# A change to a kernel

A Trainium2 kernel in raw Bass. Each change is traced through the code before it is run; then its result is given, and at the end why.

## The inputs

From the reference program:

~~~python
D_MODEL = 1024
BATCH = 1
SEQ = 2048
DEPTH = 1
GRID_W = 64
NA_W = D_MODEL // 2
NA_HEAD_DIM = 64
NA_HEADS = NA_W // NA_HEAD_DIM
NA_KH = 8
NA_KW = 16
ML_W = D_MODEL // 2
ML_HEADS = 4
ML_HEAD_DIM = ML_W // ML_HEADS
MIX_W = NA_W + ML_W
ML_CHUNK = 64
CONV_W = 5
EPS = 1e-6
IN_SPLITS = (NA_W,) * 4 + (ML_W,) * 5 + (ML_HEADS,) * 4
IN_W = 4 * NA_W + 5 * ML_W + 4 * ML_HEADS
HEAD_DIM = 64
MIX_WIDTH = D_MODEL
FOURIER_WIDTH = MIX_WIDTH // 2
ATTN_WIDTH = MIX_WIDTH - FOURIER_WIDTH
N_FOURIER_GROUPS = FOURIER_WIDTH // HEAD_DIM
N_SLOTS = ATTN_WIDTH // HEAD_DIM
DILATED_CONFIGS = ((128, 1), (512, 4), (2048, 16))
N_CFG = len(DILATED_CONFIGS)
N_ATTN_HEADS = N_SLOTS * N_CFG
QKV_WIDTH = N_ATTN_HEADS * HEAD_DIM
IN_WIDTH = 2 * FOURIER_WIDTH + 3 * QKV_WIDTH + ATTN_WIDTH
SPLIT_POINTS = tuple(int(p) for p in np.cumsum([FOURIER_WIDTH, FOURIER_WIDTH, QKV_WIDTH, QKV_WIDTH, QKV_WIDTH]))
NORM_EPS = 1e-6
MASK_VALUE = -1e30
_drawn_inputs = setup_inputs
def setup_inputs(seed=0):
    out = dict(first_inputs(seed))
    for name, value in second_inputs(seed + 1).items():
        if name != "x":
            out[name + "_2"] = value
    return out
def setup_inputs(seed=0):
    import zlib
    import numpy as np
    out = dict(_drawn_inputs(seed))
    spreads = {}
    factors = {'b_ada': 3.652,
     'norm_w': 2.731,
     'conv_b': 8.0,
     'rpb': 8.0,
     'ml_norm_w': 3.635,
     'norm_w_2': 6.355,
     'q_norm_w_2': 8.0,
     'k_norm_w_2': 8.0}
    for name, (base, spread) in spreads.items():
        noise = np.random.default_rng([zlib.crc32(name.encode()), seed]).standard_normal(out[name].shape)
        drawn = base * np.exp(spread * noise) if base else spread * noise
        out[name] = __import__('jax').numpy.asarray(drawn.astype(out[name].dtype))
    for name, factor in factors.items():
        out[name] = (out[name] * factor).astype(out[name].dtype)
    return out
~~~

## The kernel

This version passes the check below. Parts that the changes do not touch are left out, as marked.

~~~python
from contextlib import ExitStack
import numpy as np
import concourse.bass as bass
from concourse import mybir
F32 = mybir.dt.float32
ALU = mybir.AluOpType
ACT = mybir.ActivationFunctionType
P = 128
T = 2048
D = 1024
KC = D // P
TB = 512
NTB = T // TB
NT = T // P
HALF = D // 2
EPS = 1e-6
BIG = 1e30
GRID_W = 64
# ... lines 19 to 22 left out
NDX = 2 * NA_KW - 1
PAIRS = HALF // P
ML_HEADS = HALF // P
RPB_PAD = 64
NA_TR = 4
NA_TC = 16
NA_RG = ROWS // NA_TR
NA_CG = GRID_W // NA_TC
NA_WW = 32
NA_WIN = (0, 8, 24, 32)
NA_KEYS = 3 * NA_TR * NA_WW
DILATIONS = (1, 4, 16)
N_CFG = len(DILATIONS)
QKV = N_CFG * HALF
def open_memory(nc, ctx, sems=None):
    def sb(name, shape, dt=F32):
        return ctx.enter_context(nc.sbuf_tensor(name, shape, dt))
    def ps(name, shape):
        return ctx.enter_context(nc.psum_tensor(name, shape, F32))
    def sem(name):
        made = ctx.enter_context(nc.semaphore(name))
        if sems is not None:
            sems.append(made)
        return made
    return sb, ps, sem
# ... lines 48 to 50 left out
def clear(nc, sems, first):
    ids = sorted(s.num for s in sems[[s.num for s in sems].index(first.num):])
    starts = [i for i in range(len(ids)) if i == 0 or ids[i] != ids[i - 1] + 1] + [len(ids)]
    with nc.Block() as block:
        @block.gpsimd
        def _(pool):
            for i, j in zip(starts, starts[1:]):
                pool.sem_clear(range(ids[i], ids[j - 1] + 1))
def modulate_and_norm(nc, t, hT):
    with ExitStack() as ctx:
        sems = []
        sb, ps, sem = open_memory(nc, ctx, sems)
# ... lines 63 to 65 left out
        ident = sb("ident0", [P, P])
# ... lines 67 to 74 left out
        one = sb("one0", [1, 1])
        mod = sb("mod", [P, 2 * KC])
        gain = sb("gain", [P, KC])
        epst = sb("eps0", [P, 1])
# ... lines 79 to 101 left out
        turned = sem("m_turned")
# ... lines 103 to 105 left out
        w_v = t["w_ada"].rearrange("a (k p) n -> p (a k) n", p=P)
        n_chunks = 3 * D // TB
        with nc.Block() as block:
            @block.sync
            def _(sp):
                sp.dma_start(c_col[:], t["c"].rearrange("a (k p) -> p (a k)", p=P), allow_slow_non_contiguous=True).then_inc(smalls, 16)
                sp.dma_start(b_col[:], t["b_ada"][:, 0:2 * D].rearrange("a (k p) -> p (a k)", p=P), allow_slow_non_contiguous=True).then_inc(smalls, 16)
                sp.dma_start(nw[:], t["norm_w"].rearrange("a (k p) -> p (a k)", p=P), allow_slow_non_contiguous=True).then_inc(smalls, 16)
                sp.dma_start(b_gate[:], t["b_ada"][0, 2 * D:3 * D].partition_broadcast(P)).then_inc(smalls, 16)
                sp.dma_start(ident[:], t["ident"]).then_inc(smalls, 16)
                for j in range(n_chunks):
                    need(sp, ada_used, j - 2)
                    sp.dma_start(ada[:, j % 3], w_v[:, :, j * TB:(j + 1) * TB]).then_inc(ada_in[j % 3], 16)
                need(sp, gate_out, 2)
                sp.dma_start(t["gate_row"], gate_b[0:1, :]).then_inc(gate_stored, 16)
                need(sp, gate_stored, 16)
            @block.scalar
            def _(act):
# ... lines 124 to 136 left out
                for g in range(NTB):
                    for k in range(0, KC, 2):
                        need(act, turned, 8 * g + k + 1)
                        nc.scalar.activation(hT[:, k, g * TB:(g + 1) * TB], ps_x[:, k % 4], ACT.Identity,
                                             bias=mod[:, k:k + 1], scale=gain[:, k:k + 1]).then_inc(out_act, 1)
# ... lines 142 to 171 left out
            def _(pe):
# ... lines 173 to 190 left out
                for g in range(NTB):
                    need(pe, scaled, 4 * g + 4)
                    for k in range(KC):
# ... lines 194 to 196 left out
                        for j in range(4):
                            last = nc.tensor.transpose(ps_x[:, k % 4, j * P:(j + 1) * P], xg[:, g, j, k * P:(k + 1) * P], ident[:])
                        last.then_inc(turned, 1)
# ... lines 200 to 352 stand in the diff
    heads = list(range(ML_HEADS))[::-1]
    with ExitStack() as ctx:
        sems = []
        sb, ps, sem = open_memory(nc, ctx, sems)
        NW = 5
        K_, Q_, Z_, V_, O_ = range(NW)
# ... lines 359 to 362 left out
        kT = sb("kT3", [P, T])
        qT = sb("qT3", [P, T])
        v1 = sb("v1", [P, NT, L])
        og = sb("og", [P, NT, P])
        state = sb("state", [P, NT, 2, L])
        rb = sb("rb", [P, 2, 2, TB])
        kw = sb("kw", [P, 2, 2, P])
        dm = sb("dm", [P, 2, 2, P])
        sd = sb("sd", [P, 2, 2, P])
        hbs = sb("hbs", [P, 2, 2, L])
        hn = sb("hn", [P, 2, 4, 2, L])
        ident = sb("ident3", [P, P])
        causal = sb("causal", [P, 2, P])
        small = sb("small3", [P, ML_HEADS, 18])
        vo_b = sb("vo_b", [P, 2, P])
        den = sb("den3", [P, 3, 4, 2])
        stats = sb("stats3", [P, NT, 6])
        mv = sb("mv3", [P, NT, 2])
# ... lines 381 to 387 stand in the diff
        small_out = sem("l_small_out")
        once = sem("l_once")
        w_in = [sem(f"l_w{i}") for i in range(NW)]
        rb_in = [sem("l_rb0"), sem("l_rb1")]
        proj = sem("l_proj")
# ... lines 393 to 422 left out
        w_v = t["w_in"].rearrange("a (k p) n -> p (a k) n", p=P)
        n_conv = 5
        NB = 4 * NW
        NA = 4 * V_
# ... lines 427 to 432 left out
        with nc.Block() as block:
            @block.sync
            def _(sp):
                def load(x, s):
                    if x > LAST:
                        return
                    if s == O_ and x == LAST:
                        sp.wait_ge(proj, NB * x + 4)
                    elif x > 0:
                        sp.wait_ge(proj, NB * (x - 1) + 4 * s + 4)
                    c0 = col[s] * HALF + heads[x] * P
                    sp.dma_start(weights(x, s), w_v[:, :, c0:c0 + P]).then_inc(w_in[s], 16)
                def fetch(x, b):
# ... lines 446 to 449 left out
                    sp.dma_start(rb[:, b % 2], t["r_rows"][:, h, b * TB:(b + 1) * TB].partition_broadcast(P)).then_inc(rb_in[b % 2], 16)
                def fetch_bias(x):
                    if x > LAST:
                        return
                    need(sp, out_dve, (NB - NA) * x)
                    h = heads[x]
# ... lines 456 to 470 stand in the diff
                    if x == 0:
                        for s in range(V_):
                            load(1, s)
                    if x < LAST:
# ... lines 475 to 477 left out
                    if x < LAST:
# ... lines 479 to 481 left out
                    fetch(x + 1, 0)
                    fetch(x + 1, 1)
# ... lines 484 to 489 stand in the diff
                    pool.wait_ge(rb_in[b % 2], 16 * (2 * x + b // 2 + 1))
                    view = rb[:, b % 2].rearrange("p d (c l) -> p d c l", l=P)
                    for dr in range(2):
                        nc.gpsimd.tensor_tensor(view[:, dr], view[:, dr], causal[:, dr].unsqueeze(1).broadcast_to([P, 4, P]), ALU.add).then_inc(masked, 1)
                def combine(x, b):
                    n = NTB * x + b
                    pool.wait_ge(divided, n + 1)
                    pool.wait_ge(o_ready, x + 1)
# ... lines 498 to 507 stand in the diff
                        mask(x, b)
                        if b >= 1:
                            combine(x, b - 1)
                    combine(x, NTB - 1)
            @block.tensor
            def _(pe):
                def project(x, m0, m1):
                    if x > LAST:
                        return
                    for m in range(m0, m1):
                        n, k = divmod(m, KC)
                        s = n // 4
                        if k == 0:
                            if n % 4 == 0:
                                pe.wait_ge(w_in[s], 16 * (x + 1))
# ... lines 523 to 567 left out
                def cross(x, c):
                    if c >= 2:
                        pe.wait_ge(cross_out, 2 * (NT * x + c - 1))
                    nc.tensor.matmul(bank[4 + c % 2][:, 0:2 * L], qT[:, c * P:(c + 1) * P], state[:, c].rearrange("p d l -> p (d l)"), start=True, stop=True).then_inc(crossed, 1)
# ... lines 572 to 577 left out
                def turn_out(x, b):
# ... lines 579 to 581 left out
                    else:
                        pe.wait_ge(h_out, NTB * x + b - 1)
                    for j in range(4):
                        last = nc.tensor.transpose(bank[2 + b % 2][:, j * P:(j + 1) * P], og[:, 4 * b + j], ident[:])
                    last.then_inc(h_turned, 1)
                pe.wait_ge(consts, 5 * 16)
# ... lines 588 to 595 stand in the diff
                    pe.wait_ge(k_ready, x + 1)
                    turn(x, 0)
# ... lines 598 to 620 left out
            def _(act):
                def evict(x, n):
                    if x > LAST:
                        return
                    s, tb = divmod(n, 4)
                    h = heads[x]
                    b = slice(tb * TB, (tb + 1) * TB)
                    act.wait_ge(proj, NB * x + n + 1)
                    if s == Z_:
                        nc.scalar.activation(mix[:, h, b], bank[n % 2][:], ACT.Silu, bias=small[:, h, 4:5]).then_inc(out_act, 1)
                    else:
                        if tb == 0:
                            need(act, conv, 2 * n_conv * (x - 1) + n_conv * (s + 1))
                        bc = 1 if s == K_ else 0
                        nc.scalar.activation(pre[:, s, 2 + b.start:2 + b.stop], bank[n % 2][:], ACT.Identity, bias=small[:, h, bc:bc + 1]).then_inc(out_act, 1)
                def weigh(x, i):
# ... lines 637 to 639 left out
                    for dr, c in ((0, i), (1, NT - 1 - i)):
                        nc.scalar.activation(kw[:, i % 2, dr], bank[2 + i % 2][:, dr * P:(dr + 1) * P], ACT.Identity,
                                             scale=gates[:, c, dr, 3, h:h + 1]).then_inc(k_weighed, 1)
                def exps(x, c):
                    h = heads[x]
                    act.wait_ge(masked, 2 * (NTB * x + c // 4 + 1))
                    need(act, scored, NT * x + max(c - 1, 0))
                    for dr in range(2):
                        last = nc.scalar.activation(dm[:, c % 2, dr], rb[:, (c // 4) % 2, dr, (c % 4) * P:(c % 4 + 1) * P], ACT.Exp, bias=gates[:, c, dr, 0, h:h + 1])
                    last.then_inc(decays, 1)
                def scale_cross(x, c):
                    h = heads[x]
                    act.wait_ge(crossed, NT * x + c + 1)
                    need(act, summed, NT * x + max(c - 1, 0))
# ... lines 654 to 662 stand in the diff
                    act.wait_ge(conv, n_conv * (2 * x + 1))
# ... lines 664 to 669 stand in the diff
                        weigh(x, i)
                        if i > 3 and i % 4 == 0:
                            evict(x + 1, i // 4 - 1)
# ... lines 673 to 682 left out
                    nc.scalar.activation(rs[:, 0], mv[:, :, 1], ACT.Sqrt, bias=epst[:, 0:1]).then_inc(rooted, 1)
# ... lines 684 to 686 left out
            def _(dve):
                def convolve(x, s, j):
# ... lines 689 to 692 left out
                    src = 1 if s == K_ else 0
# ... lines 694 to 702 left out
                def put(x, n):
# ... lines 704 to 713 left out
                    bias = vo_b[:, s - V_].unsqueeze(1).broadcast_to([P, 4, P])
# ... lines 715 to 747 left out
                def divide(x, g):
                    h = heads[x]
                    dve.wait_ge(summed, NT * x + 4 * g + 4)
                    raw = hn[:, g % 2, :, :, P]
# ... lines 752 to 759 left out
                    nc.vector.tensor_tensor(body, body, den[:, 2].rearrange("p c d -> p (c d)").unsqueeze(2).broadcast_to([P, 8, P]), ALU.mult).then_inc(divided, 1)
                def gate_out(x, b):
                    h = heads[x]
                    dve.wait_ge(h_turned, NTB * x + b + 1)
                    m = mix[:, h, b * TB:(b + 1) * TB]
                    nc.vector.scalar_tensor_tensor(out=m, in0=bank[2 + b % 2][:], scalar=small[:, h, 17:18], in1=m, op0=ALU.mult, op1=ALU.mult).then_inc(h_out, 1)
                def values(x):
# ... lines 767 to 770 left out
                    put(x, NA + 1)
                    convolve(x, Q_, 3)
                    convolve(x, Q_, 4)
                    for n in range(NA + 2, NB):
                        put(x, n)
                        if n == NA + 3:
# ... lines 777 to 784 stand in the diff
                for x in range(ML_HEADS):
                    h = heads[x]
# ... lines 787 to 810 left out
def grid_tables(sp, t, zero, zeroed, padded):
    flat = 2 * PAIRS * NDY * NDX
    pad = t["rpb_pad"]
    need(sp, zeroed, 1)
    sp.dma_start(pad[0:1, 0:RPB_PAD], zero[:]).then_inc(padded, 16)
    sp.dma_start(pad[0:1, RPB_PAD + flat:2 * RPB_PAD + flat], zero[:]).then_inc(padded, 16)
    sp.dma_start(pad[0:1, RPB_PAD:RPB_PAD + flat], t["rpb"].rearrange("a h y x -> a (h y x)")).then_inc(padded, 16)
# ... lines 818 to 823 left out
class GridTail:
    def __init__(self, nc, ctx, sems):
        sb, ps, sem = open_memory(nc, ctx, sems)
# ... lines 827 to 847 left out
    def scale(self, nc, dve, mix, g):
# ... lines 849 to 859 left out
    def scale_last(self, nc, dve, mix, bank):
        g = PAIRS - 1
        for c in range(NA_CG):
            dst = self.o.rearrange("p (r c x) -> p c r x", c=NA_CG, x=NA_TC)[:, c]
            src = bank[4 + c][:, :].rearrange("p (r x) -> p r x", x=NA_TC)[:, :, ::-1]
# ... lines 865 to 869 left out
def grid_attention(nc, t, hT, mix, shared, late):
# ... lines 871 to 883 left out
    with ExitStack() as ctx:
        sems = []
        sb, ps, sem = open_memory(nc, ctx, sems)
        K_, V_, Q_, Z_ = range(4)
# ... lines 888 to 891 left out
        kT = late.wo[:, 4:6].rearrange("p s n -> p (s n)")
# ... lines 893 to 896 left out
        inner = sb("inner1", [P, NA_CG, NA_KEYS])
# ... lines 898 to 903 left out
        ident = sb("ident_na", [P, P])
        small = sb("small1", [P, 4, PAIRS])
        bank = [ps(f"n{i}", [P, TB]) for i in range(8)]
        consts = sem("n_consts")
        once = sem("n_once")
        saved = sem("n_saved")
        w_in = [sem(f"n_w{i}") for i in range(4)]
        raw_in = sem("n_raw_in")
        tables = sem("n_tables")
        proj = sem("n_proj")
# ... lines 914 to 919 left out
        turned = sem("n_turned")
# ... lines 921 to 926 left out
        w_v = t["w_in"].rearrange("a (k p) n -> p (a k) n", p=P)
        scale = float(GRID_W) ** -0.5
        NU = NA_RG * NA_CG
        T_BANK = 4
        O_BANK = 7
# ... lines 932 to 987 left out
            def _(pool):
                pool.wait_ge(consts, 16 * 9)
                nc.gpsimd.tensor_scalar(small[:, 0], small[:, 0], -scale, None, ALU.mult).then_inc(once, 1)
                for g in range(PAIRS):
                    pool.wait_ge(raw_in, 16 * 2 * NA_CG * NA_TR * (g + 1))
                    for c in range(NA_CG):
                        by_y = edge[:, c].rearrange("p (r x y) -> p r y x", x=NA_WW, y=NA_TR)
                        shut = colm[:, c].unsqueeze(1).unsqueeze(1).broadcast_to([P, 3, NA_TR, NA_WW])
                        nc.gpsimd.tensor_tensor(by_y, shut, inner[:, c].rearrange("p (r y x) -> p r y x", x=NA_WW, y=NA_TR), ALU.subtract).then_inc(tables, 1)
                    for c in range(NA_CG):
                        pool.wait_ge(tables, 2 * NA_CG * g + c + 1)
                        hidden = rowm[:, :].rearrange("p (r y) -> p r y", y=NA_TR).unsqueeze(2).broadcast_to([P, 3, NA_WW, NA_TR])
                        nc.gpsimd.tensor_tensor(inner[:, c].rearrange("p (r x y) -> p r x y", x=NA_WW, y=NA_TR), edge[:, c].rearrange("p (r x y) -> p r x y", x=NA_WW, y=NA_TR), hidden, ALU.add).then_inc(tables, 1)
                pool.wait_ge(v_turned, 8 * PAIRS)
                late.widen(nc, pool)
# ... lines 1003 to 1231 left out
def project_first(nc, t, mix_na, shared, hT, late):
    x_src = t["x"][0].rearrange("(b p) d -> b p d", p=P)
    y_dst = t["x1"].rearrange("(b p) d -> b p d", p=P)
    ML = PAIRS
    h2 = P // 2
    with ExitStack() as ctx:
        sems = []
        sb, ps, sem = open_memory(nc, ctx, sems)
        NS = 4
# ... lines 1241 to 1250 left out
        epst = sb("a_eps", [P, 1])
        st = sb("a_st", [P, NT, 6])
        ident = sb("a_ident", [P, P])
        bank = [ps(f"a{i}", [P, TB]) for i in range(8)]
# ... lines 1255 to 1257 left out
        once = sem("a_once")
# ... lines 1259 to 1277 left out
        turned = sem("a_turned")
        out = sem("a_out")
        stored = [sem(f"a_stored{i}") for i in range(NS)]
# ... lines 1281 to 1551 left out
def project_second(nc, t, mix_f, mix_att, hT, w, late, tail):
    x_src = t["x1"].rearrange("(b p) d -> b p d", p=P)
    y_dst = t["out"][0].rearrange("(b p) d -> b p d", p=P)
    NX = 6
    NJ = NT // 2
    with ExitStack() as ctx:
        sems = []
        sb, ps, sem = open_memory(nc, ctx, sems)
# ... lines 1560 to 1564 left out
        bank = tail.bank
# ... lines 1566 to 1572 left out
        stored = [sem(f"z_stored{i}") for i in range(NX)]
# ... lines 1574 to 1584 left out
            def _(sp):
                def load(b):
                    sp.dma_start(y[b % NX], x_src[b]).then_inc(x_in[b % NX], 16)
                for b in range(NX):
                    load(b)
                for b in range(NT):
                    if b % 2 == 0:
                        sp.wait_ge(held, 7 * (b // 2) + 5)
                    else:
                        sp.wait_ge(held, 7 * (b // 2) + 7)
                        sp.wait_ge(joined, 3 * (b // 2) + 3)
                    sp.dma_start(y_dst[b], y[b % NX]).then_inc(stored[b % NX], 16)
                    if b + NX < NT:
                        sp.wait_ge(stored[b % NX], 16 * (b // NX + 1))
                        load(b + NX)
                for s in range(NX):
                    sp.wait_ge(stored[s], 16 * len(range(s, NT, NX)))
# ... lines 1602 to 1676 left out
            def _(act):
                tail.collect(nc, act, bank, PAIRS - 1)
                for j in range(NJ):
                    act.wait_ge(prod, done(j, 1))
                    need(act, held, 7 * (j - 4) + 4)
                    nc.scalar.copy(m1[:, j % 4], bank[bank_of(j, 1)][:]).then_inc(m1_out, 1)
# ... lines 1683 to 1741 left out
        sb, ps, sem = open_memory(nc, ctx, sems)
        self.hT = hT
# ... lines 1744 to 1747 left out
        self.raw, self.mixed = tiles[:, 0:4], tiles[:, 4:8]
# ... lines 1749 to 1758 left out
        sb, _, _ = open_memory(nc, ctx)
# ... lines 1760 to 1778 left out
        w_v = t["w_in_2"].rearrange("(k p) n -> p k n", p=P)
# ... lines 1780 to 1782 left out
        raw, mixed = self.raw, self.mixed
# ... lines 1784 to 1819 left out
        rows = lambda k0, b: [self.hT[:, k0 + k, (2 * j + b) * TB:(2 * j + b + 1) * TB] for k in range(h)]
# ... lines 1821 to 1842 left out
    def add(self, nc, dve, bank, n, j, i, dst=None):
# ... lines 1844 to 1880 left out
        sb, ps, sem = open_memory(nc, ctx, sems)
        U = T // (P // 2)
        self.rows = sb("mix_f", [P, PAIRS, T])
# ... lines 1884 to 1905 left out
        self.w_in = [sem("c_w0"), sem("c_w1")]
# ... lines 1907 to 1980 left out
def dilated_attention(nc, t, seven, late):
# ... lines 1982 to 1985 left out
    NA = PAIRS * N_CFG
# ... lines 1987 to 2004 left out
    with ExitStack() as ctx:
        sems = []
        sb, ps, sem = open_memory(nc, ctx, sems)
        seven.buffers(nc, ctx)
        kT = sb("kT6", [P, T])
# ... lines 2010 to 2018 left out
        bias = sb("bias6", [P, 2, N_CFG, wide])
        ident = sb("ident6", [P, P])
        ones = sb("ones6", [P, P])
        qk_w = sb("qk_w6", [P, 2, N_CFG * PAIRS])
        epst = sb("eps6", [P, 1])
# ... lines 2024 to 2026 left out
        bank = [ps(f"d{i}", [P, TB]) for i in range(8)]
        T_BANK, S_BANK, O_BANK = 4, 6, 7
        consts = sem("d_consts")
        once = sem("d_once")
        zeroed = sem("d_zeroed")
# ... lines 2032 to 2050 left out
        turned = sem("d_turned")
# ... lines 2052 to 2055 left out
        w_v = t["w_in_2"].rearrange("(k p) n -> p k n", p=P)
# ... lines 2057 to 2327 left out
                def project(n, j, i):
                    if n % 5 in (0, 2, 4) and j == 0 and i <= 4:
                        a = N_CFG * (n // 5) + n % 5 // 2
                        need(pe, biased, U * a - (BU if i <= 2 else 0))
                    seven.product(nc, pe, bank, n, j, i)
# ... lines 2333 to 2630 left out
        sb, ps, sem = open_memory(nc, ctx, sems)
# ... lines 2632 to 2637 left out
        self.bank = [ps(f"f{i}", [P, TB]) for i in range(8)]
# ... lines 2639 to 2683 left out
        for tb in range(NTB):
# ... lines 2685 to 2694 left out
        sems = []
        sb, ps, sem = open_memory(nc, ctx, sems)
# ... lines 2697 to 2706 left out
        one = sb("one5", [1, 1])
        bank = tail.bank
        consts = sem("f_consts")
        once = sem("f_once")
        w_in = [sem(f"f_w{i}") for i in range(2)]
        wd_in = sem("f_wd_in")
        trig_in = [sem(f"f_trig{i}") for i in range(NTR)]
        proj = sem("f_proj")
# ... lines 2715 to 2718 left out
        zeroed = sem("f_zeroed")
# ... lines 2720 to 2723 left out
        w_v = t["w_in_2"].rearrange("(k p) n -> p k n", p=P)
# ... lines 2725 to 2768 left out
            def _(pool):
                nc.gpsimd.memset(wd[:], 0.0).then_inc(once, 1)
                nc.gpsimd.memset(one[:], 1.0).then_inc(once, 1)
                nc.gpsimd.memset(ue[:], 0.0).then_inc(once, 1)
                late.factors_pool(nc, pool, last_pair)
                late.weights_pool(nc, pool, last_pair)
                for m in range(late.PIECES):
                    late.combine(nc, pool, last_pair, m, mix_att[:, last_pair, m * late.NQ:(m + 1) * late.NQ])
                pool.wait_ge(proj, 8 * PAIRS)
                tail.make(nc, pool, late)
# ... lines 2779 to 2862 left out
            def _(dve):
                late.lower_dve(nc, dve, last_pair)
                late.invert_dve(nc, dve, last_pair)
                dve.wait_ge(once, 3)
                for g in range(PAIRS):
                    dve.wait_ge(zeroed, g + 1)
                    nc.vector.memset(ue[:, 1, 0:1], 0.0).then_inc(folded, 1)
                    for i, op in enumerate((ALU.add, ALU.subtract)):
                        nc.vector.tensor_tensor(ue[:, i, 1:H], u[:, 2:M:2], u[:, T - 2:M:-2], op).then_inc(folded, 1)
                        nc.vector.tensor_tensor(ue[:, i, H:M], u[:, 1:M:2], u[:, T - 1:M:-2], op).then_inc(folded, 1)
                    dve.wait_ge(coef, 3 * g + 3)
                    if g < last_pair:
                        tail.join(nc, dve, bank, g)
                        dve.wait_ge(out_act, 8 * g + 8)
                        nc.vector.tensor_tensor(mix[:, g], u[:], mix[:, g], ALU.mult).then_inc(mixed, 1)
        clear(nc, sems, sems[0])
def shape_constants():
    idx = np.arange(P)
    ident = np.eye(P, dtype=np.float32)
    pick = np.zeros((P, 2, P), np.float32)
    pick[P - 1, 0] = 1.0
    pick[0, 1] = 1.0
    fresh = np.ones((1, T), np.float32)
# ... lines 2886 to 2910 left out
    scale = 1.0 / np.sqrt(T * half)
    chan = np.stack([np.kron(np.eye(2), np.cos(small)), np.kron(np.eye(2), np.sin(small))], axis=1) * scale
    alternate = np.where(np.arange(M) % 2, -1.0, 1.0).astype(np.float32)[None, :]
    return {"block_ones": block_ones, "alibi": alibi, "trig": trig, "chan_trig": chan.astype(np.float32),
            "alternate": alternate, "na_cols": na_cols, "na_rows": na_rows, "fold": np.concatenate([np.eye(half)] * 2).astype(np.float32),
            "grid_ones": np.stack([block_ones, 1 - block_ones], axis=1), "ident": ident, "pick": pick, "fresh": fresh, "causal": causal}
def build(nc, t):
    with ExitStack() as ctx:
        sb, _, _ = open_memory(nc, ctx)
        hT = sb("hT", [P, KC, T])
        modulate_and_norm(nc, t, hT)
# ... lines 2922 to 2933 stand in the diff
            grid_attention(nc, t, hT, mix_na, mix_ml, grid_tail)
            project_first(nc, t, mix_na, mix_ml, hT, grid_tail)
            clear(nc, sems, sems[0])
        sems = []
        seven = SevenProducts(nc, ctx, sems, hT)
        late = Combine(nc, ctx, sems)
        dilated_attention(nc, t, seven, late)
        with ExitStack() as inner:
            tail_sems = []
            tail = FourierTail(nc, inner, hT, seven.room, tail_sems)
            fourier(nc, t, hT, late.rows, seven.room[:, 0:4], seven.w, late, tail)
            project_second(nc, t, late.rows, seven.room[:, 0:4], hT, seven.w, late, tail)
            clear(nc, tail_sems, tail_sems[0])
        clear(nc, sems, sems[0])
# ... lines 2948 to 2974 left out
~~~

## The check

Each version is built for the chip and then run in the instruction-level simulator with its race detector on. The run must end, and the outputs must be finite and agree with the reference within bounds. A version can fail by a data race, a semaphore race, a deadlock, NaN or inf, wrong values, a read of memory that it has not written, or a refusal by the build. The simulator fills memory that was never written with NaN and refuses most reads of bytes that still belong to an earlier tile.

## Change 1, to the kernel above

~~~diff
--- before.py
+++ after.py
@@ -200,153 +200,7 @@
                 for j in range(4, n_chunks):
                     modulation(j)
         clear(nc, sems, sems[0])
-def gate_rows(nc, t, hT, gates, decay):
-    with ExitStack() as ctx:
-        sems = []
-        sb, ps, sem = open_memory(nc, ctx, sems)
-        wg = sb("wg", [P, KC, P])
-        bg = sb("bg", [P, 1])
-        ident = sb("ident1", [P, P])
-        pick = sb("pick", [P, 2, P])
-        raw = sb("graw", [P, T])
-        gi = sb("gi", [36, T])
-        gf = sb("gf", [36, T])
-        la = sb("la", [36, T])
-        lf = sb("lf", [36, T])
-        fresh = sb("fresh", [36, T])
-        bsum = sb("bsum", [36, T])
-        m = sb("mrun", [36, T])
-        r = sb("rrow", [36, T])
-        m_prev = sb("m_prev", [36, NT])
-        rn = fresh
-        quant = [sb("quant0", [P, T]), sb("quant1", [P, T])]
-        one = sb("one1", [P, 1])
-        pg = ps("pg", [P, 4, TB])
-        pq = ps("pq", [P, 2, TB])
-        pd = ps("pd", [P, 2, TB])
-        zero = sb("rpb_zero", [1, RPB_PAD])
-        zeroed = sem("g_zeroed")
-        padded = sem("g_padded")
-        cleared = sem("g_cleared")
-        loaded = sem("g_loaded")
-        proj = sem("g_proj")
-        raw_out = sem("g_raw_out")
-        d = sem("g_dve")
-        a = sem("g_act")
-        rows_act = sem("g_rows_act")
-        rows_out = sem("g_rows_dve")
-        turned = sem("g_turned")
-        cols_out = sem("g_cols")
-        picked = sem("g_picked")
-        stored = sem("g_stored")
-        col0 = 9 * HALF
-        w_v = t["w_in"].rearrange("a (k p) n -> p (a k) n", p=P)
-        with nc.Block() as block:
-            @block.sync
-            def _(sp):
-                sp.dma_start(ident[:], t["ident"]).then_inc(loaded, 16)
-                sp.dma_start(pick[:], t["pick"]).then_inc(loaded, 16)
-                sp.dma_start(fresh[:], t["fresh"][0, :].partition_broadcast(36)).then_inc(loaded, 16)
-                sp.wait_ge(cleared, 2)
-                for q in range(4):
-                    n = ML_HEADS
-                    sp.dma_start(wg[:, :, 32 * q:32 * q + n], w_v[:, :, col0 + n * q:col0 + n * q + n]).then_inc(loaded, 16)
-                    sp.dma_start(bg[32 * q:32 * q + n, 0:1], t["b_in"][0, col0 + n * q:col0 + n * q + n].unsqueeze(1)).then_inc(loaded, 16)
-                grid_tables(sp, t, zero, zeroed, padded)
-                sp.wait_ge(rows_out, 2)
-                for i in range(2):
-                    sp.dma_start(t["r_rows"][i], rn[32 * i:32 * i + ML_HEADS, :]).then_inc(stored, 16)
-                sp.wait_ge(stored, 32)
-                sp.wait_ge(padded, 48)
-            @block.gpsimd
-            def _(pool):
-                nc.gpsimd.memset(wg[:], 0.0).then_inc(cleared, 1)
-                nc.gpsimd.memset(bg[:], 0.0).then_inc(cleared, 1)
-                nc.gpsimd.memset(zero[:], 0.0).then_inc(zeroed, 1)
-                nc.gpsimd.memset(gi[:], 0.0).then_inc(cleared, 1)
-                nc.gpsimd.memset(gf[:], 0.0).then_inc(cleared, 1)
-                nc.gpsimd.memset(quant[0][:], 0.0).then_inc(cleared, 1)
-                nc.gpsimd.memset(quant[1][:], 0.0).then_inc(cleared, 1)
-                nc.gpsimd.memset(one[:], 1.0).then_inc(cleared, 1)
-                nc.gpsimd.memset(m_prev[:], 0.0).then_inc(cleared, 1)
-            @block.tensor
-            def _(pe):
-                pe.wait_ge(loaded, 11 * 16)
-                for tb in range(NTB):
-                    for k in range(KC):
-                        last = nc.tensor.matmul(pg[:, tb], wg[:, k], hT[:, k, tb * TB:(tb + 1) * TB], start=(k == 0), stop=(k == KC - 1))
-                    last.then_inc(proj, 1)
-                pe.wait_ge(rows_out, 4)
-                pe.wait_ge(rows_act, 6)
-                for n in range(2 * NT // 4):
-                    if n >= 2:
-                        pe.wait_ge(cols_out, n - 1)
-                    for j in range(4):
-                        dr, c = divmod(4 * n + j, NT)
-                        last = nc.tensor.transpose(pq[:, n % 2, j * P:(j + 1) * P], quant[dr][:, c * P:(c + 1) * P], ident[:])
-                    last.then_inc(turned, 1)
-                pe.wait_ge(cols_out, 2 * NT // 4)
-                for dr in range(2):
-                    nc.tensor.matmul(pd[:, dr, 0:NT * ML_HEADS], pick[:, dr], gates[:, :, dr, 1, :], start=True, stop=True).then_inc(picked, 1)
-            @block.scalar
-            def _(act):
-                act.wait_ge(loaded, 11 * 16)
-                act.wait_ge(cleared, 8)
-                for tb in range(NTB):
-                    act.wait_ge(proj, tb + 1)
-                    nc.scalar.activation(raw[:, tb * TB:(tb + 1) * TB], pg[:, tb], ACT.Identity, bias=bg[:, 0:1]).then_inc(raw_out, 1)
-                act.wait_ge(d, 4)
-                nc.scalar.activation(la[:], gf[:], ACT.Abs).then_inc(a, 1)
-                act.wait_ge(a, 1)
-                nc.scalar.activation(la[:], la[:], ACT.Exp, scale=-1.0).then_inc(a, 1)
-                act.wait_ge(a, 2)
-                nc.scalar.activation(la[:], la[:], ACT.Ln, bias=one[0:36, 0:1]).then_inc(a, 1)
-                act.wait_ge(d, 12)
-                for dr in range(2):
-                    way = slice(None) if dr == 0 else slice(None, None, -1)
-                    rows = slice(32 * dr, 32 * dr + ML_HEADS)
-                    q = quant[dr]
-                    nc.scalar.activation(q[32:36, :][:, way], la[rows, :], ACT.Exp).then_inc(rows_act, 1)
-                    nc.scalar.activation(q[64:68, :][:, way], m[rows, :], ACT.Exp, scale=-1.0).then_inc(rows_act, 1)
-                    nc.scalar.activation(q[96:100, :][:, way], lf[rows, :], ACT.Exp).then_inc(rows_act, 1)
-            @block.vector
-            def _(dve):
-                dve.wait_ge(cleared, 8)
-                dve.wait_ge(raw_out, NTB)
-                n = ML_HEADS
-                nc.vector.tensor_copy(gi[0:n, :], raw[0:n, :]).then_inc(d, 1)
-                nc.vector.tensor_copy(gf[0:n, :], raw[32:32 + n, :]).then_inc(d, 1)
-                nc.vector.tensor_copy(gi[32:32 + n, :], raw[64:64 + n, ::-1]).then_inc(d, 1)
-                nc.vector.tensor_copy(gf[32:32 + n, :], raw[96:96 + n, ::-1]).then_inc(d, 1)
-                dve.wait_ge(a, 3)
-                dve.wait_ge(d, 4)
-                nc.vector.scalar_tensor_tensor(out=lf[:], in0=gf[:], scalar=0.0, in1=la[:], op0=ALU.min, op1=ALU.subtract).then_inc(d, 1)
-                dve.wait_ge(loaded, 11 * 16)
-                dve.wait_ge(d, 5)
-                nc.vector.tensor_tensor_scan(bsum[:], fresh[:], lf[:], 0.0, ALU.mult, ALU.add).then_inc(d, 1)
-                nc.vector.tensor_tensor_scan(m[:], lf[:], gi[:], 0.0, ALU.add, ALU.max).then_inc(d, 1)
-                dve.wait_ge(d, 7)
-                nc.vector.tensor_copy(m_prev[:, 1:NT], m[:, P - 1:T - P:P]).then_inc(d, 1)
-                nc.vector.tensor_tensor(r[:], bsum[:], m[:], ALU.subtract).then_inc(d, 1)
-                nc.vector.tensor_tensor(gi[:], gi[:], bsum[:], ALU.subtract).then_inc(d, 1)
-                dve.wait_ge(d, 10)
-                by_chunk = lambda x: x[:, :].rearrange("p (c l) -> p c l", l=P)
-                nc.vector.tensor_tensor(by_chunk(la), by_chunk(r), m_prev[:, :].unsqueeze(2).broadcast_to([36, NT, P]), ALU.add).then_inc(d, 1)
-                nc.vector.tensor_tensor(by_chunk(lf), by_chunk(gi), r[:, P - 1:T:P].unsqueeze(2).broadcast_to([36, NT, P]), ALU.add).then_inc(d, 1)
-                nc.vector.tensor_copy(rn[0:n, :], r[0:n, :]).then_inc(rows_out, 1)
-                nc.vector.tensor_copy(rn[32:32 + n, :], r[32:32 + n, ::-1]).then_inc(rows_out, 1)
-                nc.vector.tensor_copy(quant[0][0:n, :], gi[0:n, :]).then_inc(rows_out, 1)
-                nc.vector.tensor_copy(quant[1][0:n, :], gi[32:32 + n, ::-1]).then_inc(rows_out, 1)
-                for k in range(2 * NT // 4):
-                    dve.wait_ge(turned, k + 1)
-                    dr, c = divmod(4 * k, NT)
-                    src = pq[:, k % 2].rearrange("p (c q h) -> p c q h", c=4, q=4)[:, :, :, 0:n]
-                    nc.vector.tensor_copy(gates[:, c:c + 4, dr], src).then_inc(cols_out, 1)
-                for dr in range(2):
-                    dve.wait_ge(picked, dr + 1)
-                    nc.vector.tensor_copy(decay[:, dr], pd[:, dr, 0:NT * n].rearrange("p (c h) -> p c h", h=n)).then_inc(d, 1)
-        clear(nc, sems, sems[0])
-def mlstm(nc, t, hT, mix, gates, decay):
+def mlstm(nc, t, hT, mix):
     L = P + 1
     NS = NT - 1
     LAST = ML_HEADS - 1
@@ -381,7 +235,40 @@
         rs = sb("rs3", [P, 2, NT])
         epst = sb("eps3", [P, 1])
         bank = [ps(f"m{i}", [P, TB]) for i in range(8)]
-        small_rows = hn[0:18, :, :, :, :].rearrange("p a b c l -> p (a b c l)")[:, 0:HALF]
+        small_rows = kw[0:18, :, :, :].rearrange("p a b l -> p (a b l)")
+        gates = sb("gates", [P, NT, 2, 4, ML_HEADS])
+        decay = sb("decay", [P, 2, NT, ML_HEADS])
+        bg = sb("bg", [P, 1])
+        one = sb("one1", [P, 1])
+        zero = sb("rpb_zero", [1, RPB_PAD])
+        m_prev = sb("m_prev", [36, NT])
+        wg = mix[:, heads[LAST], KC * P:2 * KC * P].rearrange("p (k n) -> p k n", n=P)
+        quant = [state[:, :, :, :].rearrange("p c d l -> p (c d l)")[:, i * T:(i + 1) * T] for i in range(2)]
+        raw = og[:, :, :].rearrange("p c l -> p (c l)")
+        pick = dm[:, :, :, :].rearrange("p a b l -> p (a b l)")[:, 0:2 * P].rearrange("p (a l) -> p a l", a=2)
+        gi = kT[0:36]
+        gf = r = qT[0:36]
+        la = v1[0:36, :, :].rearrange("p c l -> p (c l)")[:, 0:T]
+        lf = rb[0:36, :, :, :].rearrange("p a b l -> p (a b l)")
+        fresh = rn = hn[0:36, :, :, :, :].rearrange("p a b c l -> p (a b c l)")[:, 0:T]
+        bsum = mix[0:36, heads[1]]
+        m = mix[0:36, heads[2]]
+        zeroed = sem("g_zeroed")
+        padded = sem("g_padded")
+        cleared = sem("g_cleared")
+        loaded = sem("g_loaded")
+        gproj = sem("g_proj")
+        raw_out = sem("g_raw_out")
+        d = sem("g_dve")
+        a = sem("g_act")
+        rows_act = sem("g_rows_act")
+        rows_out = sem("g_rows_dve")
+        gturned = sem("g_turned")
+        cols_out = sem("g_cols")
+        picked = sem("g_picked")
+        stored = sem("g_stored")
+        col0 = 9 * HALF
+        GB = 2 * NT // 4
         consts = sem("l_consts")
         causal_in = sem("l_causal_in")
         small_turned = sem("l_small_turned")
@@ -456,15 +343,28 @@
                     sp.dma_start(vo_b[:], t["b_in"][0, 6 * HALF:8 * HALF].rearrange("(m n) -> m n", m=2)[:, h * P:(h + 1) * P].partition_broadcast(P)).then_inc(vo_in, 16)
                 load(0, K_)
                 sp.dma_start(ident[:], t["ident"]).then_inc(consts, 16)
+                sp.wait_ge(cleared, 2)
+                for q in range(4):
+                    n = ML_HEADS
+                    sp.dma_start(wg[:, :, 32 * q:32 * q + n], w_v[:, :, col0 + n * q:col0 + n * q + n]).then_inc(loaded, 16)
+                    sp.dma_start(bg[32 * q:32 * q + n, 0:1], t["b_in"][0, col0 + n * q:col0 + n * q + n].unsqueeze(1)).then_inc(loaded, 16)
                 b_rows = t["b_in"][0, 4 * HALF:9 * HALF].rearrange("(m n) -> m n", m=5)
                 w_rows = t["conv_w"][0].rearrange("j (m n) -> (j m) n", m=2)
                 c_rows = t["conv_b"][0, :].rearrange("(m n) -> m n", m=2)
                 for n, rows in ((0, b_rows), (5, w_rows), (15, c_rows), (17, t["ml_norm_w"])):
                     sp.dma_start(small_rows[n:n + rows.shape[0]], rows).then_inc(consts, 16)
+                sp.dma_start(fresh, t["fresh"][0, :].partition_broadcast(36)).then_inc(loaded, 16)
                 for s in range(Q_, NW):
                     load(0, s)
+                sp.dma_start(pick, t["pick"]).then_inc(loaded, 16)
                 sp.dma_start(causal[:], t["causal"]).then_inc(causal_in, 16)
                 fetch_bias(0)
+                grid_tables(sp, t, zero, zeroed, padded)
+                sp.wait_ge(rows_out, 2)
+                for i in range(2):
+                    sp.dma_start(t["r_rows"][i], rn[32 * i:32 * i + ML_HEADS, :]).then_inc(stored, 16)
+                sp.wait_ge(stored, 32)
+                sp.wait_ge(rows_act, 6)
                 fetch(0, 0)
                 fetch(0, 1)
                 for x in range(ML_HEADS):
@@ -484,6 +384,7 @@
                     if x < LAST:
                         load(x + 2, Q_)
                         load(x + 2, Z_)
+                sp.wait_ge(padded, 48)
             @block.gpsimd
             def _(pool):
                 def mask(x, b):
@@ -498,10 +399,22 @@
                     nc.gpsimd.tensor_tensor(hn[:, b % 2, :, 0, 0:P], hn[:, b % 2, :, 0, 0:P], hn[:, b % 2, :, 1, 0:P], ALU.add).then_inc(both, 1)
                     pool.wait_ge(both, n + 1)
                     nc.gpsimd.tensor_tensor(og[:, 4 * b:4 * b + 4], og[:, 4 * b:4 * b + 4], hn[:, b % 2, :, 0, 0:P], ALU.mult).then_inc(gated, 1)
+                nc.gpsimd.memset(wg, 0.0).then_inc(cleared, 1)
+                nc.gpsimd.memset(bg[:], 0.0).then_inc(cleared, 1)
                 nc.gpsimd.memset(pre[:], 0.0).then_inc(once, 1)
+                nc.gpsimd.memset(epst[:], EPS).then_inc(once, 1)
+                nc.gpsimd.memset(one[:], 1.0).then_inc(once, 1)
+                nc.gpsimd.memset(zero[:], 0.0).then_inc(zeroed, 1)
+                nc.gpsimd.memset(gi, 0.0).then_inc(cleared, 1)
+                nc.gpsimd.memset(gf, 0.0).then_inc(cleared, 1)
+                nc.gpsimd.memset(m_prev[:], 0.0).then_inc(cleared, 1)
+                nc.gpsimd.memset(quant[0], 0.0).then_inc(cleared, 1)
+                nc.gpsimd.memset(quant[1], 0.0).then_inc(cleared, 1)
+                pool.wait_ge(rows_act, 6)
                 nc.gpsimd.memset(v1[:], 1.0).then_inc(once, 1)
-                nc.gpsimd.memset(state[:], 0.0).then_inc(once, 1)
-                nc.gpsimd.memset(epst[:], EPS).then_inc(once, 1)
+                pool.wait_ge(gturned, GB)
+                nc.gpsimd.memset(state[:, 0, 0], 0.0).then_inc(once, 1)
+                nc.gpsimd.memset(state[:, NT - 1, 1], 0.0).then_inc(once, 1)
                 pool.wait_ge(causal_in, 16)
                 for x in range(ML_HEADS):
                     for b in range(NTB):
@@ -588,8 +501,29 @@
                 for h in range(ML_HEADS):
                     last = nc.tensor.transpose(bank[2][:, 18 * h:18 * h + 18], small_rows[:, h * P:(h + 1) * P], ident[0:18, 0:18])
                 last.then_inc(small_turned, 1)
-                project(0, 0, NA * KC)
-                pe.wait_ge(once, 4)
+                project(0, 0, 2 * KC)
+                pe.wait_ge(loaded, 8 * 16)
+                pe.wait_ge(small_out, 1)
+                for tb in range(NTB):
+                    for k in range(KC):
+                        last = nc.tensor.matmul(bank[2 + tb][:], wg[:, k], hT[:, k, tb * TB:(tb + 1) * TB], start=(k == 0), stop=(k == KC - 1))
+                    last.then_inc(gproj, 1)
+                project(0, 2 * KC, 10 * KC)
+                pe.wait_ge(rows_out, 4)
+                pe.wait_ge(rows_act, 6)
+                for n in range(GB):
+                    if n >= 2:
+                        pe.wait_ge(cols_out, n - 1)
+                    for j in range(4):
+                        dr, c = divmod(4 * n + j, NT)
+                        last = nc.tensor.transpose(bank[6 + n % 2][:, j * P:(j + 1) * P], quant[dr][:, c * P:(c + 1) * P], ident[:])
+                    last.then_inc(gturned, 1)
+                    project(0, 10 * KC + 2 * n, 10 * KC + 2 * n + 2)
+                pe.wait_ge(loaded, 10 * 16)
+                pe.wait_ge(cols_out, GB)
+                for dr in range(2):
+                    nc.tensor.matmul(bank[2 + dr][:, 0:NT * ML_HEADS], pick[:, dr], gates[:, :, dr, 1, :], start=True, stop=True).then_inc(picked, 1)
+                pe.wait_ge(once, 6)
                 for x in range(ML_HEADS):
                     for n in range(NA, NB):
                         project_turned(x, n)
@@ -654,9 +588,35 @@
                     for dr in range(2):
                         nc.scalar.activation(hbs[:, c % 2, dr], bank[4 + c % 2][:, dr * L:(dr + 1) * L], ACT.Identity,
                                              scale=gates[:, c, dr, 1, h:h + 1]).then_inc(cross_out, 1)
+                def gate_rows(dr):
+                    way = slice(None) if dr == 0 else slice(None, None, -1)
+                    rows = slice(32 * dr, 32 * dr + ML_HEADS)
+                    q = quant[dr]
+                    nc.scalar.activation(q[32:36, :][:, way], la[rows, :], ACT.Exp).then_inc(rows_act, 1)
+                    nc.scalar.activation(q[64:68, :][:, way], m[rows, :], ACT.Exp, scale=-1.0).then_inc(rows_act, 1)
+                    nc.scalar.activation(q[96:100, :][:, way], lf[rows, :], ACT.Exp).then_inc(rows_act, 1)
                 act.wait_ge(small_out, 1)
-                act.wait_ge(once, 4)
-                for n in range(NA):
+                act.wait_ge(once, 3)
+                evict(0, 0)
+                evict(0, 1)
+                act.wait_ge(loaded, 8 * 16)
+                for tb in range(NTB):
+                    act.wait_ge(gproj, tb + 1)
+                    nc.scalar.activation(raw[:, tb * TB:(tb + 1) * TB], bank[2 + tb][:], ACT.Identity, bias=bg[:, 0:1]).then_inc(raw_out, 1)
+                act.wait_ge(d, 4)
+                nc.scalar.activation(la, gf, ACT.Abs).then_inc(a, 1)
+                act.wait_ge(a, 1)
+                nc.scalar.activation(la, la, ACT.Exp, scale=-1.0).then_inc(a, 1)
+                act.wait_ge(a, 2)
+                nc.scalar.activation(la, la, ACT.Ln, bias=one[0:36, 0:1]).then_inc(a, 1)
+                for n in range(2, 6):
+                    evict(0, n)
+                act.wait_ge(cleared, 7)
+                act.wait_ge(d, 12)
+                gate_rows(0)
+                evict(0, 6)
+                gate_rows(1)
+                for n in range(7, NA):
                     evict(0, n)
                 for x in range(ML_HEADS):
                     h = heads[x]
@@ -664,6 +624,8 @@
                     nc.scalar.activation(kT[:], kT[:], ACT.Silu, bias=small[:, h, 16:17]).then_inc(soft_k, 1)
                     act.wait_ge(conv, n_conv * (2 * x + 2))
                     nc.scalar.activation(qT[:], qT[:], ACT.Silu, bias=small[:, h, 15:16]).then_inc(soft_q, 1)
+                    if x == 0:
+                        act.wait_ge(d, 14)
                     act.wait_ge(out_dve, (NB - NA) * (x + 1))
                     nc.scalar.activation(og[:], og[:], ACT.Sigmoid).then_inc(o_ready, 1)
                     for i in range(NS):
@@ -777,8 +739,42 @@
                             scale_keys(x)
                 dve.wait_ge(small_turned, 1)
                 nc.vector.tensor_copy(small[:], bank[2][:, 0:18 * ML_HEADS].rearrange("p (h n) -> p h n", h=ML_HEADS)).then_inc(small_out, 1)
-                dve.wait_ge(small_out, 1)
-                dve.wait_ge(once, 4)
+                dve.wait_ge(cleared, 7)
+                dve.wait_ge(raw_out, NTB)
+                n = ML_HEADS
+                nc.vector.tensor_copy(gf[0:n, :], raw[32:32 + n, :]).then_inc(d, 1)
+                nc.vector.tensor_copy(gf[32:32 + n, :], raw[96:96 + n, ::-1]).then_inc(d, 1)
+                nc.vector.tensor_copy(gi[0:n, :], raw[0:n, :]).then_inc(d, 1)
+                nc.vector.tensor_copy(gi[32:32 + n, :], raw[64:64 + n, ::-1]).then_inc(d, 1)
+                dve.wait_ge(a, 3)
+                dve.wait_ge(d, 4)
+                nc.vector.scalar_tensor_tensor(out=lf, in0=gf, scalar=0.0, in1=la, op0=ALU.min, op1=ALU.subtract).then_inc(d, 1)
+                dve.wait_ge(loaded, 10 * 16)
+                dve.wait_ge(d, 5)
+                nc.vector.tensor_tensor_scan(bsum, fresh, lf, 0.0, ALU.mult, ALU.add).then_inc(d, 1)
+                nc.vector.tensor_tensor_scan(m, lf, gi, 0.0, ALU.add, ALU.max).then_inc(d, 1)
+                dve.wait_ge(d, 7)
+                nc.vector.tensor_copy(m_prev[:, 1:NT], m[:, P - 1:T - P:P]).then_inc(d, 1)
+                nc.vector.tensor_tensor(r, bsum, m, ALU.subtract).then_inc(d, 1)
+                nc.vector.tensor_tensor(gi, gi, bsum, ALU.subtract).then_inc(d, 1)
+                dve.wait_ge(d, 10)
+                by_chunk = lambda x: x.rearrange("p (c l) -> p c l", l=P)
+                nc.vector.tensor_tensor(by_chunk(la), by_chunk(r), m_prev[:, :].unsqueeze(2).broadcast_to([36, NT, P]), ALU.add).then_inc(d, 1)
+                nc.vector.tensor_tensor(by_chunk(lf), by_chunk(gi), r[:, P - 1:T:P].unsqueeze(2).broadcast_to([36, NT, P]), ALU.add).then_inc(d, 1)
+                nc.vector.tensor_copy(rn[0:n, :], r[0:n, :]).then_inc(rows_out, 1)
+                nc.vector.tensor_copy(rn[32:32 + n, :], r[32:32 + n, ::-1]).then_inc(rows_out, 1)
+                nc.vector.tensor_copy(quant[0][0:n, :], gi[0:n, :]).then_inc(rows_out, 1)
+                nc.vector.tensor_copy(quant[1][0:n, :], gi[32:32 + n, ::-1]).then_inc(rows_out, 1)
+                for k in range(GB):
+                    dve.wait_ge(gturned, k + 1)
+                    dr, c = divmod(4 * k, NT)
+                    src = bank[6 + k % 2][:].rearrange("p (c q h) -> p c q h", c=4, q=4)[:, :, :, 0:n]
+                    nc.vector.tensor_copy(gates[:, c:c + 4, dr], src).then_inc(cols_out, 1)
+                for dr in range(2):
+                    dve.wait_ge(picked, dr + 1)
+                    nc.vector.tensor_copy(decay[:, dr], bank[2 + dr][:, 0:NT * n].rearrange("p (c h) -> p c h", h=n)).then_inc(d, 1)
+                dve.wait_ge(once, 6)
+                dve.wait_ge(d, 14)
                 for j in range(n_conv):
                     convolve(0, K_, j)
                 values(0)
@@ -2922,12 +2918,7 @@
         with ExitStack() as first:
             sb_1, _, _ = open_memory(nc, first)
             mix_ml = sb_1("mix_ml", [P, ML_HEADS, T])
-            with ExitStack() as inner:
-                sb_in, _, _ = open_memory(nc, inner)
-                gates = sb_in("gates", [P, NT, 2, 4, ML_HEADS])
-                decay = sb_in("decay", [P, 2, NT, ML_HEADS])
-                gate_rows(nc, t, hT, gates, decay)
-                mlstm(nc, t, hT, mix_ml, gates, decay)
+            mlstm(nc, t, hT, mix_ml)
             sems = []
             mix_na = sb_1("mix_na", [P, PAIRS, T])
             grid_tail = GridTail(nc, first, sems)
~~~

### Trace

1. Hunks in order.
   - `gate_rows` is removed as a function, with its buffers, its block and its `clear`. `mlstm` loses the arguments `gates, decay`.
   - `small_rows` moves from `hn` to `kw`. `gates`, `decay`, `bg`, `one`, `zero` and `m_prev` become tiles of `mlstm`. `wg`, `quant`, `raw`, `pick`, `gi`, `gf`/`r`, `la`, `lf`, `fresh`/`rn`, `bsum` and `m` become views of `mix`, `state`, `og`, `dm`, `kT`, `qT`, `v1`, `rb` and `hn`. The `g_*` semaphores move in.
   - SP: the eight `wg`/`bg` loads, `fresh`, `pick`, `grid_tables`, the `r_rows` stores, and waits on `cleared`, `rows_out`, `stored`, `rows_act` and `padded`.
   - Pool: new memsets, and `v1` and `state` memsets held back; `once` now reaches 6.
   - PE: gate matmuls into banks 2 to 5, transposes into banks 6 and 7, picks into banks 2 and 3, with `project(0, ...)` split around them.
   - ACT and DVE: the gate arithmetic is placed before the head loop. `build` drops the inner scope.

2. View sizes. `state` holds 16*2*129 = 4128 elements, and `quant` needs 4096. `v1` and `hn` hold 2064 each against T = 2048. `og` and `rb` hold 2048. `kw` holds 512 = HALF, and `dm` holds 512 against 256 for `pick`. `wg` is columns 1024 to 2047 of `mix[:, 0]`, since `heads` is [3, 2, 1, 0]. All fit. `bsum` lies in `mix[0:36, 2]` and `m` in `mix[0:36, 1]`. Head 0's lower half may be used by `weights`, whose lines are left out; `wg` uses only the upper half. SBUF growth is a few hundred bytes, while the outer `gates` and `decay` tiles disappear.

3. Does `fresh` overwrite `small_rows`, which once lay in `hn`? `small_rows` is now in `kw`, so no. The first later writer of `kw` is `weigh`, on ACT, which has passed `act.wait_ge(small_out, 1)`; that follows the transposes reading `small_rows`. Closed.

4. Counts on engine-driven semaphores. `cleared`: `wg` 1, `bg` 2, `gi` 3, `gf` 4, `m_prev` 5, `quant` 6 and 7. SP's wait for 2 covers `wg` and `bg`; DVE and ACT wait for 7. `once`: `pre`, `epst`, `one` make 3, `v1` 4, two `state` slices 6. `d`: four copies 4, `lf` 5, scans 7, `m_prev`, `r`, `gi` 10, `la`, `lf` 12, two `decay` copies 14. Each is raised by one engine only, and the constants agree.

5. DMA-driven `loaded`. SP runs `sp.dma_start(wg[:, :, 32 * q:32 * q + n], ...).then_inc(loaded, 16)` and the `bg` load for q = 0 to 3: eight increments, 128 in all. With four `consts` DMAs between, it then issues `sp.dma_start(fresh, ...).then_inc(loaded, 16)`, and after `load(0, s)` also `sp.dma_start(pick, ...).then_inc(loaded, 16)`. The total is 160. PE and ACT both run `wait_ge(loaded, 8 * 16)`. Can 128 be met while one of the first eight is unfinished?

6. Test. SP has no wait on `loaded` or on anything fed by it between the `bg` load of q = 3 and the `fresh` or `pick` DMA. `load(0, s)` skips its waits for x = 0, as neither printed branch applies. So ten increments can be in flight together. With seven of the first eight finished plus `fresh`, the count is 7*16 + 16 = 128, and the last `wg` slice may still be landing. The Trainium skill's DMA page says that completion is not FIFO per issuing engine, and that with two DMAs in flight on one semaphore a wait can pass before the earlier one has fully landed. Issue order on SP therefore does not close it.

7. Does another wait protect the reads? PE's `nc.tensor.matmul(bank[2 + tb][:], wg[:, k], ...)` follows `loaded >= 128` and `small_out >= 1`; the latter only covers `consts` and `small_turned`. ACT reads `bg[:, 0:1]` after the same 128 and `gproj`, which derives from PE's 128. Nothing else orders the `wg` loads before PE's reads. The removed code waited for `11 * 16`, its full total, on PE, ACT and DVE, so this ambiguity was absent there. `causal` has its own `causal_in` beside the full wait on `consts`, 5 * 16. The suspicion stands.

8. The other DMA counts. `pe.wait_ge(loaded, 10 * 16)` and DVE's `10 * 16` are full totals. `stored` 32 and `padded` 48 are full totals too. Of the waits on `loaded`, `stored` and `padded`, only the 128 is partial.

9. Deadlock. PE projects blocks 0 and 1, then gates, then blocks 2 to 9. ACT evicts 0 and 1, does `raw` and `la`, evicts 2 to 5, then waits for `d` 12. DVE reaches 12 from `raw_out`, `a` 3 and `loaded` 160, with no need for the later projections or transposes. ACT then evicts 6 and onwards, freeing PE. PE's transposes need `rows_out` 4 and `rows_act` 6, both reached. `project(0, 10 * KC + 2 * n, ...)` for n = 0 to 7 ends at 96 = `NA * KC`. Pool waits for `rows_act` 6 and `gturned` 8, then raises `once` to 6. No cycle.

10. Reuse of the views. `la`: ACT's last read precedes `rows_act` 6, for which Pool waits before the `v1` memset. `quant`: `gturned` GB precedes the `state` memsets, and DVE's later work waits for `once` 6. `lf`: SP waits for `rows_act` 6 before `fetch(0, 0)`. `rn`: `stored` 32 precedes the fetches, and the printed chain through `masked` and `decays` follows them. `pick`: ACT waits for `d` 14 at x = 0; `raw`: DVE itself waits for `d` 14 before `values(0)`. `gf` becomes `r` only after `d` 7, past the `lf` operation. All close.

11. PSUM. Bank 2 is rewritten by the gate matmul after `small_out`; picks rewrite banks 2 and 3 after the `raw_out` to `rows_out` chain. Banks 6 and 7 are paced by `cols_out, n - 1`. The dropped DVE wait on `small_out` is replaced transitively: ACT waits on it before `raw_out`, which DVE waits for. `state` slots other than the two zeroed ones depend on recurrence lines left out.

12. Weighing. The one fault that follows from printed lines is the partial wait `loaded >= 8 * 16` on a semaphore that `fresh` and `pick` also raise with no order between. Different increments can meet that wait, and the reads of `wg` that depend on it are then unordered too; the ambiguous wait comes first. The forecast is that the race detector reports a semaphore race on `g_loaded`. The residual doubt is whether the detector treats DMAs of one queue as finishing in order.

Verdict before the run: it fails with a semaphore race (chance of passing: 13 in 100).

### Result

The version failed with a semaphore race.

~~~text
SemaphoreRace: PE (I-779) waits for semaphore $128 g_loaded >= 128, which can be met by SP (I-511) (incremented it to 16), SP (I-512) (incremented it to 32), SP (I-513) (incremented it to 48), SP (I-514) (incremented it to 64), SP (I-515) (incremented it to 80), SP (I-516) (incremented it to 96), SP (I-517) (incremented it to 112), SP (I-518) (incremented it to 128) and also by SP (I-513) (incremented it to 48), SP (I-514) (incremented it to 64), SP (I-515) (incremented it to 80), SP (I-516) (incremented it to 96), SP (I-517) (incremented it to 112), SP (I-518) (incremented it to 128), SP (I-523) (incremented it to 144), SP (I-528) (incremented it to 160): on hardware the wait may pass after either.
~~~

## Trying a fix

Steps 5 to 7 found this fault. The PE wait I-779 is `pe.wait_ge(loaded, 8 * 16)`: SP's I-511 to I-518 are the eight `wg` and `bg` loads, and I-523 and I-528 match `fresh` and `pick`. A repair must give those two their own count; ACT's equal wait is mended too.

~~~diff
--- before.py
+++ after.py
@@ -258,4 +258,5 @@
         cleared = sem("g_cleared")
         loaded = sem("g_loaded")
+        fresh_in = sem("g_fresh_in")
         gproj = sem("g_proj")
         raw_out = sem("g_raw_out")
@@ -354,8 +355,8 @@
                 for n, rows in ((0, b_rows), (5, w_rows), (15, c_rows), (17, t["ml_norm_w"])):
                     sp.dma_start(small_rows[n:n + rows.shape[0]], rows).then_inc(consts, 16)
-                sp.dma_start(fresh, t["fresh"][0, :].partition_broadcast(36)).then_inc(loaded, 16)
+                sp.dma_start(fresh, t["fresh"][0, :].partition_broadcast(36)).then_inc(fresh_in, 16)
                 for s in range(Q_, NW):
                     load(0, s)
-                sp.dma_start(pick, t["pick"]).then_inc(loaded, 16)
+                sp.dma_start(pick, t["pick"]).then_inc(fresh_in, 16)
                 sp.dma_start(causal[:], t["causal"]).then_inc(causal_in, 16)
                 fetch_bias(0)
@@ -520,5 +521,5 @@
                     last.then_inc(gturned, 1)
                     project(0, 10 * KC + 2 * n, 10 * KC + 2 * n + 2)
-                pe.wait_ge(loaded, 10 * 16)
+                pe.wait_ge(fresh_in, 2 * 16)
                 pe.wait_ge(cols_out, GB)
                 for dr in range(2):
@@ -750,5 +751,5 @@
                 dve.wait_ge(d, 4)
                 nc.vector.scalar_tensor_tensor(out=lf, in0=gf, scalar=0.0, in1=la, op0=ALU.min, op1=ALU.subtract).then_inc(d, 1)
-                dve.wait_ge(loaded, 10 * 16)
+                dve.wait_ge(fresh_in, 2 * 16)
                 dve.wait_ge(d, 5)
                 nc.vector.tensor_tensor_scan(bsum, fresh, lf, 0.0, ALU.mult, ALU.add).then_inc(d, 1)
~~~

On `loaded`, 8 * 16 becomes the full total for PE and ACT, and `fresh_in` is awaited only at its total of 32, so neither wait can be met by different increments. SP issues both moved DMAs without waiting on the gate work, so no cycle appears. The patch takes one more semaphore, whose clearing rests on a left-out line. The main risk is a second fault among the reused views or in left-out lines that the first one hid. Chance of passing: 80 in 100.

The patched version passed the check.

The run confirms that giving `fresh` and `pick` a count of their own removes the race; the patched version was not run on a chip. The patch cures the fault and keeps the partial start on `wg` and `bg`. The sentence that a repair must give the two DMAs their own count is too strict: waits of PE and ACT for all ten loads, or a wait of SP for the first eight before it issues `fresh`, would also remove the race. DVE needs only `fresh` but waits for `pick` too, as the change did with `10 * 16`. The forecast's "without waiting on the gate work" overlooks `sp.wait_ge(cleared, 2)`, which Pool meets without waiting.

## Why change 1 failed

A wait for part of the total of a semaphore that only DMAs raise is safe only if the increments it does not count come after the wait, or after those it counts. Neither held here: the message shows the wait met by two different sets of increments, and the Trainium skill's page on DMA says that with two DMAs in flight on one semaphore a wait can pass before the earlier one has landed. A run on a chip could go wrong: the gate matmul could read a `wg` slice before its data lands. Before the change every consumer waited for the full `11 * 16`.

The trace in hindsight. Steps 5 to 7 decided it, and step 8's finding that, of the waits it lists, only the one for 128 is partial holds. The result settles step 12's doubt for this wait: the detector does not take the increments of these DMAs, though of one queue, as landing in order. Apart from the two waits for 160, now waits for 32 on `fresh_in`, the patched version keeps the views, counts and wait order of steps 9 to 11, and it passed in the simulator. Step 11's `state` slots and step 2's `weights` rested on left-out lines.

To carry over. When a consumer waits for only part of a semaphore's total, check that each increment the wait does not count is ordered after the wait, or after the increments it counts. If neither holds, it can help to meet the wait: order it, wait for the full total, or give it a semaphore of its own.
